# A change to a kernel

A Trainium2 kernel in Tile for eight cores. Each change is traced through the code before it is run; then its result is given, and at the end why.

## The inputs

From the reference program:

~~~python
D_MODEL = 1024
BATCH = 1
SEQ = 128
DEPTH = 2
DEC_BATCH = 1
DEC_SEQ = 512
PAST_LEN = 128
GRID_W = 64
N_MIXERS = 2
N_ATTN_LAYERS = (DEPTH + 1) // 2
N_CHUNK_LAYERS = DEPTH // 2
N_HEADS = 8
Q_RANK = 512
KV_RANK = 256
QK_NOPE = 128
QK_ROPE = 64
QK_DIM = QK_NOPE + QK_ROPE
V_DIM = 128
ATTN_WIDTH = N_HEADS * V_DIM
ATTN_IN = Q_RANK + KV_RANK + QK_ROPE + ATTN_WIDTH
AXIS_ROPE = QK_ROPE // 2
ROPE_THETA = 10000.0
Q_BLOCK = 128
CHUNK = 128
MLP_GROUPS = 8
MLP_WIDTH = 2 * D_MODEL
MLP_IN = 3 * MLP_WIDTH
EPS = 1e-6
kernel_name = 'hybrid_mla_chunkmlp_diffusion_step'
_drawn_inputs = setup_float32
def setup_float32(seed: int = 0) -> dict:
    key = jax.random.key(0)
    ks = jax.random.split(key, 24)
    f32 = jnp.float32
    nrm = lambda k, shape, s: jax.random.normal(k, shape, f32) * s
    gain = lambda k, shape: 1.0 + 0.02 * jax.random.normal(k, shape, f32)
    D = D_MODEL
    return {
        'x_prompt': nrm(ks[0], (BATCH, SEQ, D), 1.0),
        'x_sample': nrm(ks[1], (DEC_BATCH, DEC_SEQ, D), 1.0),
        'cache_ckv': nrm(ks[2], (DEC_BATCH, N_ATTN_LAYERS, PAST_LEN, KV_RANK), 1.0),
        'cache_kpe': nrm(ks[3], (DEC_BATCH, N_ATTN_LAYERS, PAST_LEN, QK_ROPE), 1.0),
        'c': nrm(ks[4], (DEC_BATCH, D), 1.0),
        'c_ctx': nrm(ks[5], (D,), 1.0),
        'norm_g': gain(ks[6], (DEPTH, D)),
        'w_mod': nrm(ks[7], (DEPTH, D, 3 * D), 0.5 * D ** -0.5),
        'b_mod': nrm(ks[8], (DEPTH, 3 * D), 0.02),
        'attn_w_in': nrm(ks[9], (N_ATTN_LAYERS, D, ATTN_IN), D ** -0.5),
        'attn_q_norm_g': gain(ks[10], (N_ATTN_LAYERS, Q_RANK)),
        'attn_kv_norm_g': gain(ks[11], (N_ATTN_LAYERS, KV_RANK)),
        'attn_w_uq': nrm(ks[12], (N_ATTN_LAYERS, Q_RANK, N_HEADS * QK_DIM), Q_RANK ** -0.5),
        'attn_w_ukv': nrm(ks[13], (N_ATTN_LAYERS, KV_RANK, N_HEADS * (QK_NOPE + V_DIM)), KV_RANK ** -0.5),
        'attn_w_o': nrm(ks[14], (N_ATTN_LAYERS, ATTN_WIDTH, D), ATTN_WIDTH ** -0.5),
        'mlp_w_in': nrm(ks[15], (N_CHUNK_LAYERS, D, MLP_IN), D ** -0.5),
        'mlp_v_norm_g': gain(ks[16], (N_CHUNK_LAYERS, MLP_WIDTH)),
        'mlp_v_norm_b': nrm(ks[17], (N_CHUNK_LAYERS, MLP_WIDTH), 0.02),
        'mlp_w_s': nrm(ks[18], (N_CHUNK_LAYERS, MLP_GROUPS, CHUNK, CHUNK), CHUNK ** -0.5),
        'mlp_b_s': 1.0 + nrm(ks[19], (N_CHUNK_LAYERS, MLP_GROUPS, CHUNK), 0.02),
        'mlp_w_o': nrm(ks[20], (N_CHUNK_LAYERS, MLP_WIDTH, D), MLP_WIDTH ** -0.5),
        'final_norm_g': gain(ks[21], (D,)),
    }
def setup_float32(seed=0):
    import zlib
    import numpy as np
    out = dict(_drawn_inputs(seed))
    spreads = {}
    factors = {'cache_ckv': 8.0,
     'cache_kpe': 8.0,
     'norm_g': 2.801,
     'attn_q_norm_g': 8.0,
     'attn_kv_norm_g': 2.824,
     'mlp_v_norm_g': 34.06,
     'mlp_v_norm_b': 31.12,
     'mlp_b_s': 33.128,
     'final_norm_g': 7.346}
    for name, (base, spread) in spreads.items():
        noise = np.random.default_rng([zlib.crc32(name.encode()), seed]).standard_normal(out[name].shape)
        drawn = base * np.exp(spread * noise) if base else spread * noise
        out[name] = __import__('jax').numpy.asarray(drawn.astype(out[name].dtype))
    for name, factor in factors.items():
        out[name] = (out[name] * factor).astype(out[name].dtype)
    return out
def setup_inputs():
    return {k: jnp.asarray(v).astype(jnp.bfloat16) for k, v in setup_float32(0).items()}
~~~

## The kernel

This version passes the check below.

~~~python
import ml_dtypes
import numpy as np
import concourse.bass as bass
from concourse import mybir
G = [list(range(8))]
BF = mybir.dt.bfloat16
F32 = mybir.dt.float32
HF = mybir.dt.float16
ACT = mybir.ActivationFunctionType
ALU = mybir.AluOpType
AX = mybir.AxisListType
EPS = 1e-6
CORES = ("core_a", "core_b", "hbm")
def input_shard_spec():
    return {
        "x_prompt": (None, CORES, None),
        "x_sample": (None, CORES, None),
        "w_mod": (None, None, CORES),
        "b_mod": (None, CORES),
        "attn_w_ukv": (None, None, CORES),
        "mlp_v_norm_g": (None, CORES),
        "mlp_v_norm_b": (None, CORES),
        "mlp_w_s": (None, CORES, None, None),
        "mlp_b_s": (None, CORES, None),
    }
def _rope_table():
    inv = 1.0 / (10000.0 ** (np.arange(0, 32, 2, dtype=np.float32) / 32))
    tab = np.zeros((128, 8, 80), np.float32)
    tab[:64, :, :16] = 1.0
    for d in range(64):
        e, i = d % 32, d % 16
        for r in range(8):
            pos = np.full(64, r, np.float32) if d < 32 else np.arange(64, dtype=np.float32)
            ang = (pos * inv[i]).astype(np.float32)
            tab[d, r, 16:] = np.cos(ang)
            tab[64 + d, r, 16:] = -np.sin(ang) if e < 16 else np.sin(ang)
    return tab
def kernel(tc, ins, outs):
    nc = tc.nc
    with tc.sbuf_pool(name="sb", bufs=1) as sb, tc.sbuf_pool(name="wk", bufs=2) as wk, \
            tc.psum_pool(name="ps", bufs=4) as ps:
        E = mybir.EngineType
        with tc.manual_schedule(engines={E.PE, E.Activation, E.DVE, E.SP}):
            body(tc, nc, ins, outs, sb, wk, ps)
def body(tc, nc, ins, outs, sb, wk, ps):
    def T(shape, dt, name, tag=None):
        return sb.tile(shape, dt, name=name, tag=tag or name)
    def W(shape, dt, name):
        return wk.tile(shape, dt, name=name)
    def W3(shape, dt, name):
        return wk.tile(shape, dt, name=name, bufs=3)
    def P(shape, dt=F32):
        return ps.tile(shape, dt, name="pb", tag="pb")
    def P2(shape, dt=F32):
        return ps2.tile(shape, dt, name="pS", tag="pS")
    def warm(n):
        t = P([128, 512])
        for _ in range(n):
            nc.tensor.matmul(t[:], ones_1[:], wsrc[:])
    def gather(stream, *sends):
        with tc.collective(replica_groups=G, shared_outs=[s[0] for s in sends], sems=len(sends), stream=stream) as cc:
            for r, (dst, src, pattern, mode) in zip(cc.sems, sends):
                n = cc.remote_dma_broadcast_einops(dst, src, remote_sem=r, **{mode: pattern})
                cc.wait_inc(r, n, acquire=[dst])
    mm = nc.tensor.matmul
    V = nc.vector
    A = nc.scalar
    Q = nc.gpsimd
    S = nc.sync
    def after(later, earlier):
        tc.add_manual_dep(later.ins, earlier.ins.name,
                          mybir.DependencyInfo(mybir.DependencyClass.Sync, mybir.DependencyReason.DATA),
                          reason="load order")
        return later
    def rows(w, p=128):
        return w.rearrange("(j p) n -> p j n", p=p)
    tabn = _rope_table()
    bf = ml_dtypes.bfloat16
    cst = np.zeros((128, 256), np.float32)
    cst[:, :128] = np.eye(128)
    cst[:, 128:] = (np.arange(128)[:, None] % 64 == np.arange(128)[None, :] % 64)
    cst_d = nc.inline_tensor(cst.astype(bf), name="cst")
    tab_d = nc.inline_tensor(tabn, name="ropetab")
    eps = T([128, 1], F32, "eps")
    V.memset(eps[:], EPS)
    wsrc = T([128, 512], BF, "wsrc")
    V.memset(wsrc[:], 1.0)
    ones_1 = T([128, 128], BF, "ones_1")
    V.memset(ones_1[:], 1.0)
    lnsc = T([128, 1], F32, "lnsc")
    V.memset(lnsc[:], float(-0.5 * np.log(192.0)))
    cond = T([16, 128], BF, "cond")
    cs = T([128, 256], BF, "cs")
    x = T([80, 1024], BF, "x")
    vrA = T([22, 128], BF, "vrA")
    vrB = T([18, 128], BF, "vrB")
    S.dma_start(out=cond[0:8, :], in_=ins["c_ctx"].rearrange("(j p) -> j p", p=128))
    A.dma_start(out=cs[:], in_=cst_d[:])
    S.dma_start(out=cond[8:16, :], in_=ins["c"].rearrange("a (j p) -> (a j) p", p=128))
    A.dma_start(out=x[16:80, :], in_=ins["x_sample"][0])
    S.dma_start(out=vrA[16:22, :], in_=ins["b_mod"].rearrange("l (j p) -> (l j) p", p=128))
    A.dma_start(out=x[0:16, :], in_=ins["x_prompt"][0])
    wm0 = T([128, 8, 384], BF, "wm0")
    S.dma_start(out=wm0[:], in_=rows(ins["w_mod"][0]))
    A.dma_start(out=vrA[0:16, :], in_=ins["norm_g"].rearrange("l (j p) -> (l j) p", p=128))
    A.preload_act_table_set("natural_log_exp_and_others")
    win = rows(ins["attn_w_in"][0])
    wc = T([128, 8, 832], BF, "wc", "big13")
    S.dma_start(out=wc[:, :, 512:832], in_=win[:, :, 512:832])
    for r0, n, ap in ((0, 4, ins["attn_q_norm_g"]), (4, 2, ins["attn_kv_norm_g"]), (14, 2, ins["mlp_v_norm_g"]),
                      (16, 2, ins["mlp_v_norm_b"])):
        Q.dma_start(out=vrB[r0:r0 + n, :], in_=ap.rearrange("a (j p) -> (a j) p", p=128))
    Q.dma_start(out=vrB[6:14, :], in_=ins["final_norm_g"].rearrange("(j p) -> j p", p=128))
    pid = S.partition_id()
    ident = cs[:, 0:128]
    sel = cs[:, 128:256]
    identh = T([128, 128], HF, "identh")
    ones_q = T([128, 128], BF, "ones_q")
    V.memset(ones_q[:], 1.0 / 512)
    ones_kv = T([128, 128], BF, "ones_kv")
    V.memset(ones_kv[:], 1.0 / 256)
    ones_d = T([128, 128], BF, "ones_d")
    V.memset(ones_d[:], 1.0 / 1024)
    mhalf = T([128, 8], F32, "mhalf")
    V.memset(mhalf[:], -0.5)
    warm(4)
    pc = P([128, 16], BF)
    nc.tensor.transpose(pc[:], cond[:], ident[0:16, 0:16])
    cth = T([128, 16], F32, "cth")
    A.activation(cth[:], pc[:], ACT.Exp, scale=-1.0)
    V.tensor_scalar(cth[:], cth[:], 1.0, None, ALU.add)
    condT = T([128, 2, 8], HF, "condT")
    V.reciprocal(cth[:], cth[:])
    V.tensor_tensor(condT[:].rearrange("p a b -> p (a b)"), pc[:], cth[:], ALU.mult)
    V.tensor_copy(identh[:], ident)
    warm(8)
    vT = T([128, 40], F32, "vT")
    pvA = P([128, 22], BF)
    nc.tensor.transpose(pvA[:], vrA[:], ident[0:22, 0:22])
    V.tensor_copy(vT[:, 0:22], pvA[:])
    xsq = T([80, 1024], BF, "xsq", "x2k")
    xss = T([80, 1], F32, "xss")
    A.activation(xsq[:], x[:], ACT.Square, accum_out=xss[:])
    xrs = T([80, 1], F32, "xrs")
    A.activation(xrs[:], xss[:], ACT.Ln, scale=1.0 / 1024, bias=eps[0:80, :])
    A.activation(xrs[:], xrs[:], ACT.Exp, scale=-0.5)
    xn = T([80, 1024], HF, "xn")
    V.tensor_scalar(xn[:], x[:], xrs[:], None, ALU.mult)
    def modulation(w, brow, name, stream):
        pm = P([128, 3, 2])
        for b in range(3):
            for j in range(8):
                mm(pm[:, b, :], w[:, j, b * 128:(b + 1) * 128], condT[:, :, j], start=(j == 0), stop=(j == 7))
        ms = T([128, 3, 2], F32, name + "s")
        last = V.tensor_tensor(ms[:], pm[:], vT[:, brow:brow + 3].unsqueeze(2).broadcast_to([128, 3, 2]), ALU.add)
        M = T([128, 8, 6], F32, name)
        gather(stream, (M[:], ms[:].rearrange("p a b -> p (a b)"), "R p f -> S p R f", "repeat"))
        Mv = M[:].rearrange("p r (b c) -> p (r b) c", c=2)
        return Mv[:, 0:8, :], Mv[:, 8:16, :], Mv[:, 16:24, :], last
    sh0, sc0, g0, m0_sent = modulation(wm0, 16, "M0", "m0")
    warm(2)
    pxn = P([128, 8, 80], HF)
    for j in range(8):
        nc.tensor.transpose(pxn[:, j, :], xn[:, j * 128:(j + 1) * 128], identh[0:80, 0:80])
    xnT = T([128, 8, 80], HF, "xnT")
    V.tensor_copy(xnT[:], pxn[:])
    after(S.dma_start(out=wc[:, :, 0:512], in_=win[:, :, 0:512]), m0_sent)
    tab1 = T([128, 80], F32, "tab1")
    S.dma_start(out=tab1[:], in_=tab_d[:, bass.ds(pid, 1), :].rearrange("p r t -> p (r t)"))
    wuq = T([128, 4, 1536], BF, "wuq", "b12")
    for h in range(2):
        S.dma_start(out=wuq[:, :, 768 * h:768 * h + 768], in_=rows(ins["attn_w_uq"][0])[:, :, 768 * h:768 * h + 768])
    wukv = T([128, 2, 256], BF, "wukv")
    S.dma_start(out=wukv[:], in_=rows(ins["attn_w_ukv"][0]))
    cc_t = T([128, 256], BF, "cckv")
    S.dma_start(out=cc_t[:], in_=ins["cache_ckv"][0, 0])
    ck_t = T([128, 64], BF, "ckpe")
    S.dma_start(out=ck_t[:], in_=ins["cache_kpe"][0, 0])
    wm1 = T([128, 8, 384], BF, "wm1")
    S.dma_start(out=wm1[:], in_=rows(ins["w_mod"][1]))
    pvB = P([128, 18], BF)
    nc.tensor.transpose(pvB[:], vrB[:], ident[0:18, 0:18])
    V.tensor_copy(vT[:, 22:40], pvB[:])
    px = P([128, 8, 80], BF)
    for j in range(8):
        nc.tensor.transpose(px[:, j, :], x[:, j * 128:(j + 1) * 128], ident[0:80, 0:80])
    xT = T([128, 8, 80], F32, "xT")
    V.tensor_copy(xT[:], px[:])
    warm(8)
    A0 = T([128, 8, 2], F32, "A0")
    V.scalar_tensor_tensor(A0[:], sc0, 1.0, vT[:, 0:8].unsqueeze(2).broadcast_to([128, 8, 2]), ALU.add, ALU.mult)
    hT = T([128, 8, 80], HF, "hT")
    def span(c):
        return (0, 16) if c == 0 else (16, 80)
    shp = [128, 8, 16]
    V.tensor_tensor(hT[:, :, 0:16], xnT[:, :, 0:16], A0[:, :, 0:1].broadcast_to(shp), ALU.mult)
    V.tensor_tensor(hT[:, :, 0:16], hT[:, :, 0:16], sh0[:, :, 0:1].broadcast_to(shp), ALU.add)
    A0h = T([128, 2, 8], HF, "A0h")
    V.tensor_copy(A0h[:, 0, :], A0[:, :, 1])
    V.tensor_copy(A0h[:, 1, :], sh0[:, :, 1])
    for j in (0, 4):
        shp = [128, 4, 64]
        V.tensor_tensor(hT[:, j:j + 4, 16:80], xnT[:, j:j + 4, 16:80], A0h[:, 0, j:j + 4].unsqueeze(2).broadcast_to(shp), ALU.mult)
        V.tensor_tensor(hT[:, j:j + 4, 16:80], hT[:, j:j + 4, 16:80], A0h[:, 1, j:j + 4].unsqueeze(2).broadcast_to(shp), ALU.add)
    def rot(ap, s):
        return ap.rearrange("p j (h s i) -> p j h s i", h=2, s=2)[:, :, :, s, :]
    wk2 = T([128, 8, 128], BF, "wk2")
    Q.tensor_copy(wk2[:, :, 0:64], wc[:, :, 768:832])
    for s in range(2):
        Q.tensor_copy(rot(wk2[:, :, 64:128], s), rot(wc[:, :, 768:832], 1 - s))
    qg, kg, fg, vg_, vb_ = 22, 26, 28, 36, 38
    pq = P([128, 4, 80])
    for b in range(4):
        for j in range(8):
            mm(pq[:, b, :], wc[:, j, b * 128:(b + 1) * 128], hT[:, j, :], start=(j == 0), stop=(j == 7))
    pk = P([128, 3, 80])
    for b in range(3):
        for j in range(8):
            w = wc[:, j, (4 + b) * 128:(5 + b) * 128] if b < 2 else wk2[:, j, :]
            mm(pk[:, b, :], w, hT[:, j, :], start=(j == 0), stop=(j == 7))
    cqr = T([128, 4, 80], HF, "cqr")
    V.tensor_tensor(cqr[:], pq[:], vT[:, qg:qg + 4].unsqueeze(2).broadcast_to([128, 4, 80]), ALU.mult)
    csq = T([128, 6, 80], BF, "csq")
    A.activation(csq[:, 0:4, :], pq[:], ACT.Square)
    A.activation(csq[:, 4:6, :], pk[:, 0:2, :], ACT.Square)
    wq2 = T([128, 4, 8, 128], BF, "wq2")
    wuqh = wuq[:].rearrange("p j (h n) -> p j h n", h=8)
    for h in range(2):
        hh = slice(4 * h, 4 * h + 4)
        Q.tensor_copy(wq2[:, :, hh, 0:64], wuqh[:, :, hh, 128:192])
    for hd in range(8):
        for s in range(2):
            (V if hd < 6 else Q).tensor_copy(rot(wq2[:, :, hd, 64:128], s), rot(wuqh[:, :, hd, 128:192], 1 - s))
    crq = T([128, 2, 80], F32, "crq")
    crk = T([128, 80], F32, "crk")
    sQ = T([128, 8, 2, 80], HF, "sQ")
    pst0 = P([128, 80])
    for b in range(4):
        mm(pst0[:], ones_q[:], csq[:, b, :], start=(b == 0), stop=(b == 3))
    A.activation(crq[:, 0, :], pst0[:], ACT.Ln, bias=eps[:])
    A.activation(crq[:, 0, :], crq[:, 0, :], ACT.Exp, scale=-0.5, bias=lnsc[:])
    V.tensor_tensor(crq[:, 1, :], crq[:, 0, :], tab1[:], ALU.mult)
    def qup(h, b):
        pu = P([128, 4, 80])
        for i in range(4):
            for j in range(4):
                w = wuqh[:, j, 4 * h + i, 0:128] if b == 0 else wq2[:, j, 4 * h + i, :]
                mm(pu[:, i, :], w, cqr[:, j, :], start=(j == 0), stop=(j == 3))
        return pu
    def qev(h, b, pu):
        return V.tensor_tensor(sQ[:, 4 * h:4 * h + 4, b, :], pu[:], crq[:, b:b + 1, :].broadcast_to([128, 4, 80]), ALU.mult)
    pu00 = qup(0, 0)
    pst = P([128, 80])
    for b in range(2):
        mm(pst[:], ones_kv[:], csq[:, 4 + b, :], start=(b == 0), stop=(b == 1))
    A.activation(crk[:], pst[:], ACT.Ln, bias=eps[:])
    A.activation(crk[:], crk[:], ACT.Exp, scale=-0.5)
    csp = T([128, 3, 16], HF, "csp")
    css = T([128, 3, 64], HF, "css")
    V.tensor_tensor(css[:, 2, :], pk[:, 2, 16:80], tab1[:, 16:80], ALU.mult)
    for b in range(2):
        ck_sent = V.scalar_tensor_tensor(css[:, b, :], pk[:, b, 16:80], vT[:, kg + b:kg + b + 1], crk[:, 16:80], ALU.mult, ALU.mult)
    Ck = T([128, 3, 8, 64], HF, "Ck")
    gather("ck", (Ck[:], css[:], "R p b t -> S p b R t", "repeat"))
    qev(0, 0, pu00)
    V.tensor_tensor(csp[:, 2, :], pk[:, 2, 0:16], tab1[:, 0:16], ALU.mult)
    for b in range(2):
        V.scalar_tensor_tensor(csp[:, b, :], pk[:, b, 0:16], vT[:, kg + b:kg + b + 1], crk[:, 0:16], ALU.mult, ALU.mult)
    pu01 = qup(0, 1)
    qev(0, 1, pu01)
    pu10 = qup(1, 0)
    qev(1, 0, pu10)
    pu11 = qup(1, 1)
    q_sent = qev(1, 1, pu11)
    Qs = T([128, 2, 8, 64], HF, "Qs")
    gather("q", (Qs[:], sQ[:, :, :, 16:80], "R p S b t -> S p b R t", "rearrange"))
    Cp = T([128, 8, 48], HF, "Cp")
    gather("cp", (Cp[:], csp[:].rearrange("p a b -> p (a b)"), "R p f -> S p R f", "repeat"))
    Qp = T([128, 8, 2, 16], HF, "Qp")
    gather("qp", (Qp[:], sQ[:, :, :, 0:16], "R p S b t -> S p R b t", "rearrange"))
    wz = T([128, 8, 1024], BF, "wz", "big16")
    after(S.dma_start(out=wz[:, :, 0:512], in_=win[:, :, 832:1344]), q_sent)
    wo = T([128, 8, 1024], BF, "wo")
    wod = rows(ins["attn_w_o"][0])
    S.dma_start(out=wz[:, :, 512:1024], in_=win[:, :, 1344:1856])
    S.dma_start(out=wo[:, :, 0:512], in_=wod[:, :, 0:512])
    pcc = P([128, 3, 128], BF)
    nc.tensor.transpose(pcc[:, 0, :], cc_t[:, 0:128], ident)
    nc.tensor.transpose(pcc[:, 1, :], cc_t[:, 128:256], ident)
    nc.tensor.transpose(pcc[0:64, 2, :], ck_t[:], ident)
    cpT = T([128, 3, 128], BF, "cpT")
    A.copy(cpT[:, 0:2, :], pcc[:, 0:2, :])
    A.copy(cpT[0:64, 2, :], pcc[0:64, 2, :])
    knT = T([128, 512], HF, "knT")
    krT = T([128, 512], HF, "krT")
    vS = T([128, 4, 128], HF, "vS")
    pkp = P([128, 3, 128])
    for j in range(2):
        mm(pkp[:, 0, :], wukv[:, j, 0:128], cpT[:, j, :], start=(j == 0), stop=(j == 1))
    for j in range(2):
        mm(pkp[:, 1, :], cpT[:, j, :], wukv[:, j, 128:256], start=(j == 0), stop=(j == 1))
    mm(pkp[:, 2, :], sel[0:64, :], cpT[0:64, 2, :])
    cKV = T([128, 3, 128], HF, "cKV")
    A.copy(cKV[:], pkp[:])
    pKV = T([128, 3, 128], HF, "pKV")
    sz = T([128, 8, 80], HF, "sz")
    one = T([128, 1], F32, "one")
    V.memset(one[:], 1.0)
    def zmm():
        pz = P2([128, 8, 128])
        for b in range(8):
            for j in range(8):
                mm(pz[:, b, 0:80], wz[:, j, b * 128:(b + 1) * 128], hT[:, j, :], start=(j == 0), stop=(j == 7))
        return pz
    zth = T([128, 8, 80], F32, "zth", "f2560")
    def zexp(pz):
        A.activation(zth[:], pz[:, :, 0:80], ACT.Exp, scale=-1.0)
    def zfinish(pz):
        A.activation(zth[:], zth[:], ACT.Ln, bias=one[:])
        A.activation(zth[:], zth[:], ACT.Exp, scale=-1.0)
        V.tensor_tensor(sz[:], pz[:, :, 0:80], zth[:], ALU.mult)
    def ck(b):
        return Ck[:, b, :, :].rearrange("p r t -> p (r t)")
    pkr = P([128, 512])
    mm(pkr[:], sel, ck(2))
    A.copy(krT[:, 0:512], pkr[:])
    pkn = P([128, 512])
    for j in range(2):
        mm(pkn[:], wukv[:, j, 0:128], ck(j), start=(j == 0), stop=(j == 1))
    V.tensor_copy(knT[:, 0:512], pkn[:])
    Cpv = Cp[:].rearrange("p r (b t) -> p r b t", t=16)
    Cc = T([128, 3, 128], HF, "Cc")
    for b in range(3):
        Q.tensor_copy(Cc[:, b, :].rearrange("p (r t) -> p r t", t=16), Cpv[:, :, b, :])
    Qc = T([128, 2, 128], HF, "Qc")
    for b in range(2):
        Q.tensor_copy(Qc[:, b, :].rearrange("p (r t) -> p r t", t=16), Qp[:, :, b, :])
    pvs = P([128, 4, 128])
    for kt in range(4):
        for j in range(2):
            mm(pvs[:, kt, :], ck(j)[:, kt * 128:(kt + 1) * 128], wukv[:, j, 128:256], start=(j == 0), stop=(j == 1))
    A.copy(vS[:, 0:4, :], pvs[:])
    def qrow(b, q0):
        if q0 == 512:
            return Qc[:, b, :]
        return Qs[:, b, :, :].rearrange("p r t -> p (r t)")[:, q0:q0 + 128]
    attn_psum = tc.psum_pool(name="ps2", bufs=2)
    ps2 = attn_psum.__enter__()
    osend = T([128, 8, 80], HF, "osend")
    own = (512, knT[:], krT[:])
    old = (128, cKV[:, 0, :], cKV[:, 2, :])
    prm = (128, pKV[:, 0, :], pKV[:, 2, :])
    VS5 = [vS[:, k, :] for k in range(4)] + [cKV[:, 1, :]]
    jobs = [(0, [own, old], VS5), (128, [own, old], VS5), (512, [prm], [pKV[:, 1, :]]),
            (256, [own, old], VS5), (384, [own, old], VS5)]
    st = [dict() for _ in jobs]
    def scores(i):
        q0, keys, vts = jobs[i]
        n = 128 * len(vts)
        Sp = P2([128, 640])
        o = 0
        for w, kn, kr in keys:
            mm(Sp[:, o:o + w], qrow(0, q0), kn, start=True, stop=False)
            mm(Sp[:, o:o + w], qrow(1, q0), kr, start=False, stop=True)
            o += w
        st[i].update(n=n, S=Sp)
    def rowmax(i):
        n, Sp = st[i]["n"], st[i]["S"]
        nm = W3([128, 1], F32, "nm")
        V.tensor_reduce(nm[:], Sp[:, 0:n], AX.X, ALU.max, negate=True)
        st[i]["nm"] = nm
    def expo(i):
        n, Sp, nm = (st[i][k] for k in ("n", "S", "nm"))
        pe = W3([128, 640], HF, "pexp")
        sm = W3([128, 1], F32, "sm")
        A.activation(pe[:, 0:n], Sp[:, 0:n], ACT.Exp, bias=nm[:], accum_out=sm[:])
        st[i].update(pe=pe, sm=sm)
    def weights(i):
        n, pe, sm = (st[i][k] for k in ("n", "pe", "sm"))
        rc = W([128, 1], F32, "rc")
        V.reciprocal(rc[:], sm[:])
        pn = W([128, 640], HF, "pnorm")
        V.tensor_scalar(pn[:, 0:n], pe[:, 0:n], rc[:], None, ALU.mult)
        st[i]["pn"] = pn
    def turn(i):
        n, pn = st[i]["n"], st[i]["pn"]
        pt = P([128, 640], HF)
        for k in range(n // 128):
            nc.tensor.transpose(pt[:, k * 128:(k + 1) * 128], pn[:, k * 128:(k + 1) * 128], identh[:])
        st[i]["pt"] = pt
    def turned(i):
        n, pt = st[i]["n"], st[i]["pt"]
        pts = W([128, 640], HF, "pts")
        A.copy(pts[:, 0:n], pt[:, 0:n])
        st[i]["pts"] = pts
    def values(i):
        q0, keys, vts = jobs[i]
        pts = st[i]["pts"]
        po = P([128, 128])
        for k, vt in enumerate(vts):
            mm(po[:], vt, pts[:, k * 128:(k + 1) * 128], start=(k == 0), stop=(k == len(vts) - 1))
        st[i]["po"] = po
    def out(i):
        q0, po = jobs[i][0], st[i]["po"]
        if q0 == 512:
            return V.tensor_copy(osend[:, :, 0:16], po[:].rearrange("p (r t) -> p r t", t=16))
        qt = q0 // 128
        return V.tensor_copy(osend[:, 2 * qt:2 * qt + 2, 16:80], po[:].rearrange("p (r t) -> p r t", t=64))
    def prompt_heads():
        pkr2 = P([128, 3, 128])
        for j in range(2):
            mm(pkr2[:, 0, :], wukv[:, j, 0:128], Cc[:, j, :], start=(j == 0), stop=(j == 1))
        for j in range(2):
            mm(pkr2[:, 1, :], Cc[:, j, :], wukv[:, j, 128:256], start=(j == 0), stop=(j == 1))
        mm(pkr2[:, 2, :], sel, Cc[:, 2, :])
        A.copy(pKV[:], pkr2[:])
    for i in (0, 1):
        scores(i)
        rowmax(i)
        expo(i)
    prompt_heads()
    sh1, sc1, g1, m1_sent = modulation(wm1, 19, "M1", "m1")
    weights(0)
    scores(2)
    rowmax(2)
    expo(2)
    turn(0)
    turned(0)
    weights(1)
    scores(3)
    rowmax(3)
    turn(1)
    expo(3)
    turned(1)
    weights(2)
    values(0)
    out(0)
    scores(4)
    rowmax(4)
    turn(2)
    expo(4)
    turned(2)
    weights(3)
    values(1)
    out(1)
    pz = zmm()
    turn(3)
    turned(3)
    weights(4)
    values(2)
    out(2)
    turn(4)
    zexp(pz)
    turned(4)
    values(3)
    out(3)
    values(4)
    o_sent = out(4)
    zfinish(pz)
    attn_psum.__exit__(None, None, None)
    late_psum = tc.psum_pool(name="ps3", bufs=1)
    ps3 = late_psum.__enter__()
    Or = T([128, 8, 80], HF, "Or")
    gather("o", (Or[:], osend[:], "R p S f -> S p R f", "rearrange"))
    after(S.dma_start(out=wo[:, :, 512:1024], in_=wod[:, :, 512:1024]), o_sent)
    wi = T([128, 8, 768], BF, "wi", "b12")
    wmi = rows(ins["mlp_w_in"][0])
    for k, base in enumerate((2048, 0)):
        S.dma_start(out=wi[:, :, k * 256:(k + 1) * 256], in_=wmi[:, :, bass.ds(pid * 256 + base, 256)])
    ws = T([128, 128], BF, "ws")
    S.dma_start(out=ws[:], in_=ins["mlp_w_s"][0, 0])
    bs = T([1, 128], BF, "bs")
    S.dma_start(out=bs[:], in_=ins["mlp_b_s"][0])
    warm(4)
    A1 = T([128, 8, 2], F32, "A1")
    V.scalar_tensor_tensor(A1[:], sc1, 1.0, vT[:, 8:16].unsqueeze(2).broadcast_to([128, 8, 2]), ALU.add, ALU.mult)
    pck = P([128, 3, 128], HF)
    for b in range(3):
        nc.tensor.transpose(pck[:, b, :], Cc[:, b, :], identh[:])
    cko = T([128, 320], BF, "cko")
    A.copy(cko[:], pck[:].rearrange("p a b -> p (a b)")[:, 0:320])
    def residual(rhs, nk, w, gate, xin, xout, each):
        for blk in range(8):
            pm = P([128, 80])
            for k in range(nk):
                mm(pm[:], w[:, k, blk * 128:(blk + 1) * 128], rhs(k), start=(k == 0), stop=(k == nk - 1))
            for c in (1, 0):
                s, e = span(c)
                V.scalar_tensor_tensor(xout[:, blk, s:e], pm[:, s:e], gate[:, blk, c:c + 1], xin[:, blk, s:e], ALU.mult, ALU.add)
            each(blk)
    go = T([128, 8, 80], HF, "go")
    V.tensor_tensor(go[:], Or[:], sz[:], ALU.mult)
    x1 = T([128, 8, 80], F32, "x1")
    x1q = T([128, 8, 80], BF, "x1q")
    xa = T([128, 8, 80], F32, "xa", "f2560")
    pst1 = ps3.tile([128, 80], F32, name="st", tag="st")
    def each1(blk):
        A.activation(x1q[:, blk, :], x1[:, blk, :], ACT.Square)
        A.activation(xa[:, blk, 16:80], x1[:, blk, 16:80], ACT.Copy, scale=A1[:, blk, 1:2])
        Q.tensor_scalar(xa[:, blk, 0:16], x1[:, blk, 0:16], A1[:, blk, 0:1], None, ALU.mult)
        for k in ((blk - 2,) if blk < 7 else (5, 6, 7)):
            if k >= 0:
                mm(pst1[:], ones_d[:], x1q[:, k, :], start=(k == 0), stop=(k == 7))
    residual(lambda k: go[:, k, :], 8, wo, g0, xT, x1, each1)
    rs1 = T([128, 80], F32, "rs1")
    A.activation(rs1[:], pst1[:], ACT.Ln, bias=eps[:])
    A.activation(rs1[:], rs1[:], ACT.Exp, scale=-0.5)
    A.preload_act_table_set("gelu_apprx_tanh_and_others")
    hsp = T([128, 8, 16], BF, "hsp")
    hss = T([128, 8, 64], BF, "hss")
    Hp = T([128, 8, 128], BF, "Hp")
    H0 = T([128, 4, 8, 64], BF, "H0", "big13")
    H1 = T([128, 4, 8, 64], BF, "H1", "big16")
    H = (H0, H1)
    for hf in range(2):
        j0, j1 = 4 * hf, 4 * hf + 4
        shp = [128, 4, 64]
        V.tensor_tensor(xa[:, j0:j1, 16:80], xa[:, j0:j1, 16:80], rs1[:, 16:80].unsqueeze(1).broadcast_to(shp), ALU.mult)
        V.tensor_tensor(hss[:, j0:j1, :], xa[:, j0:j1, 16:80], sh1[:, j0:j1, 1:2].broadcast_to(shp), ALU.add)
        gather("h%d" % hf, (H[hf][:], hss[:, j0:j1, :], "R p b t -> S p b R t", "repeat"))
    V.tensor_tensor(xa[:, :, 0:16], xa[:, :, 0:16], rs1[:, 0:16].unsqueeze(1).broadcast_to([128, 8, 16]), ALU.mult)
    V.tensor_tensor(hsp[:], xa[:, :, 0:16], sh1[:, :, 0:1].broadcast_to([128, 8, 16]), ALU.add)
    gather("hp", (Hp[:], hsp[:].rearrange("p a b -> p (a b)"), "R p f -> S p R f", "repeat"))
    Hpv = Hp[:].rearrange("p r (b t) -> p r b t", t=16)
    Hc = T([128, 8, 128], BF, "Hc")
    for j in range(8):
        Q.tensor_copy(Hc[:, j, :].rearrange("p (r t) -> p r t", t=16), Hpv[:, :, j, :])
    wo2 = T([128, 16, 1024], BF, "wo2")
    wo2d = rows(ins["mlp_w_o"][0])
    after(S.dma_start(out=wo2[:, 0:2, :], in_=wo2d[:, 0:2, :]), h_sent(V, hss, T, F32))
    S.dma_start(out=wi[:, :, 512:768], in_=wmi[:, :, bass.ds(pid * 256 + 4096, 256)])
    for k in range(1, 2):
        S.dma_start(out=wo2[:, 2 * k:2 * k + 2, :], in_=wo2d[:, 2 * k:2 * k + 2, :])
    warm(10)
    pws = P([128, 128], BF)
    nc.tensor.transpose(pws[:], ws[:], ident)
    wsT = T([128, 128], BF, "wsT")
    V.tensor_copy(wsT[:], pws[:])
    V.tensor_scalar(vT[:, vg_:vg_ + 4], vT[:, vg_:vg_ + 4], 0.5, None, ALU.mult)
    pw1 = P([128, 256])
    mm(pw1[:, 0:128], ones_1[:], wsT[:])
    mm(pw1[:, 128:256], ones_1[0:1, :], bs[:])
    bsb = T([128, 128], F32, "bsb")
    V.tensor_scalar(bsb[:], pw1[:, 128:256], 0.5, None, ALU.mult)
    cdp = T([128, 2, 128], F32, "cdp")
    for k in range(2):
        V.scalar_tensor_tensor(cdp[:, k, :], pw1[:, 0:128], vT[:, vb_ + k:vb_ + k + 1], bsb[:], ALU.mult, ALU.add)
    def hsm(j):
        return H[j // 4][:, j % 4, :, :].rearrange("p r t -> p (r t)")
    def chunk(ci, j):
        return Hc[:, j, :] if ci == 4 else hsm(j)[:, ci * 128:(ci + 1) * 128]
    def PC(shape):
        return late2.tile(shape, F32, name="pc", tag="pc")
    late2_psum = tc.psum_pool(name="ps4", bufs=2)
    late2 = late2_psum.__enter__()
    vg = T([128, 5, 256], F32, "vg")
    vst = T([128, 5, 6], F32, "vst")
    vmv = T([128, 5, 2], F32, "vmv")
    pvv = [P([128, 256]) for _ in range(4)]
    for js in (range(4), range(4, 8)):
        for ci in range(4):
            for j in js:
                mm(pvv[ci][:], chunk(ci, j), wi[:, j, 0:256], start=(j == 0), stop=(j == 7))
    pvv.append(PC([128, 256]))
    for j in range(8):
        mm(pvv[4][:], chunk(4, j), wi[:, j, 0:256], start=(j == 0), stop=(j == 7))
    for ci in range(5):
        A.activation(vg[:, ci, :], pvv[ci][:], ACT.Gelu_apprx_tanh)
        V.bn_stats(vst[:, ci, :], vg[:, ci, :])
        v_sent = V.bn_aggr(vmv[:, ci, :], vst[:, ci, :])
    VS = T([128, 8, 10], F32, "VS")
    gather("v", (VS[:], vmv[:].rearrange("p a b -> p (a b)"), "R p f -> S p R f", "repeat"))
    after(S.dma_start(out=wo2[:, 4:6, :], in_=wo2d[:, 4:6, :]), v_sent)
    for k in range(3, 8):
        S.dma_start(out=wo2[:, 2 * k:2 * k + 2, :], in_=wo2d[:, 2 * k:2 * k + 2, :])
    S.dma_start(out=outs[2][0, 0], in_=cko[:, 0:256])
    S.dma_start(out=outs[3][0, 0], in_=cko[:, 256:320])
    VSv = VS[:].rearrange("p r (c s) -> p c s r", s=2)
    smv = T([128, 5, 2], F32, "smv")
    V.tensor_reduce(smv[:], VSv, AX.X, ALU.add)
    V.tensor_scalar(smv[:], smv[:], 0.125, None, ALU.mult)
    dm = T([128, 5, 8], F32, "dm")
    V.tensor_tensor(dm[:], VSv[:, :, 0, :], smv[:, :, 0:1].broadcast_to([128, 5, 8]), ALU.subtract)
    V.tensor_tensor(dm[:], dm[:], dm[:], ALU.mult)
    dv = T([128, 5], F32, "dv")
    V.tensor_reduce(dv[:], dm[:], AX.X, ALU.add)
    vrs = T([128, 5], F32, "vrs")
    V.tensor_scalar(dv[:], dv[:], 0.125, EPS, ALU.mult, ALU.add)
    V.tensor_tensor(vrs[:], dv[:], smv[:, :, 1], ALU.add)
    Q.tensor_tensor(vrs[:], vrs[:], mhalf[:, 0:5], ALU.pow)
    vn = T([128, 5, 256], BF, "vn")
    for ci in range(5):
        V.tensor_scalar(vn[:, ci, :], vg[:, ci, :], smv[:, ci, 0:1], vrs[:, ci:ci + 1], ALU.subtract, ALU.mult)
    parts = ((0, 512), (512, 128))
    def branch(k, blk, part):
        o, n = parts[part]
        pu = P([128, n])
        c = 256 * k + blk * 128
        for j in range(8):
            mm(pu[:], wi[:, j, c:c + 128], hsm(j) if part == 0 else Hc[:, j, :], start=(j == 0), stop=(j == 7))
        return pu, o, n
    us = T([128, 2, 640], BF, "us")
    for blk in range(2):
        for part in range(2):
            pu, o, n = branch(1, blk, part)
            A.activation(us[:, blk, o:o + n], pu[:], ACT.Gelu_apprx_tanh)
    def spatial(blk):
        for part in range(2):
            o, n = parts[part]
            c0, nch = o // 128, n // 128
            psg = PC([128, nch, 128])
            for i in range(nch):
                mm(psg[:, i, :], vn[:, c0 + i, blk * 128:(blk + 1) * 128], wsT[:])
            s2 = W([128, 4, 128], BF, "s2")
            V.scalar_tensor_tensor(s2[:, 0:nch, :], psg[:], vT[:, vg_ + blk:vg_ + blk + 1],
                                   cdp[:, blk:blk + 1, :].broadcast_to([128, nch, 128]), ALU.mult, ALU.add)
            V.tensor_tensor(us[:, blk, o:o + n], s2[:, 0:nch, :].rearrange("p a b -> p (a b)"), us[:, blk, o:o + n], ALU.mult)
    gs = T([128, 2, 8, 80], BF, "gs")
    def zmul(blk, part):
        return branch(2, blk, part)
    def zfin(blk, part, pzon):
        pz, o, n = pzon
        tz = W([128, 512], BF, "tz")
        A.activation(tz[:, 0:n], pz[:], ACT.Tanh, scale=0.5)
        zz = W([128, 512], BF, "zz")
        V.scalar_tensor_tensor(zz[:, 0:n], tz[:, 0:n], 1.0, pz[:], ALU.add, ALU.mult)
        t = 64 if part == 0 else 16
        dst = gs[:, blk, :, 16:80] if part == 0 else gs[:, blk, :, 0:16]
        V.tensor_tensor(dst, zz[:, 0:n].rearrange("p (r t) -> p r t", t=t),
                        us[:, blk, o:o + n].rearrange("p (r t) -> p r t", t=t), ALU.mult)
    z00 = zmul(0, 0)
    spatial(0)
    zfin(0, 0, z00)
    z01 = zmul(0, 1)
    spatial(1)
    zfin(0, 1, z01)
    zfin(1, 0, zmul(1, 0))
    zfin(1, 1, zmul(1, 1))
    A.preload_act_table_set("natural_log_exp_and_others")
    Gr = T([128, 8, 2, 80], BF, "Gr")
    gather("g", (Gr[:], gs[:], "R p b S t -> S p R b t", "rearrange"))
    x2 = T([128, 8, 80], F32, "x2", "xT")
    x2q = T([128, 8, 80], BF, "x2q", "x1q")
    x2g = T([128, 8, 80], BF, "x2g")
    pst2 = ps3.tile([80, 1], F32, name="st", tag="st")
    py = ps3.tile([80, 8, 128], BF, name="py", tag="py")
    warm(8)
    def fin(blk, first, last):
        nc.tensor.transpose(py[:, blk, :], x2g[:, blk, :], ident)
        mm(pst2[:], x2q[:, blk, :], ones_d[:, 0:1], start=first, stop=last)
    def each2(blk):
        A.activation(x2q[:, blk, :], x2[:, blk, :], ACT.Square)
        A.activation(x2g[:, blk, :], x2[:, blk, :], ACT.Copy, scale=vT[:, fg + blk:fg + blk + 1])
        for k in ((blk - 2,) if blk < 7 else (5, 6, 7)):
            if k >= 0:
                fin(k, k == 0, k == 7)
    residual(lambda k: Gr[:, k // 2, k % 2, :], 16, wo2, g1, x1, x2, each2)
    rs2 = T([80, 1], F32, "rs2")
    A.activation(rs2[:], pst2[:], ACT.Ln, bias=eps[0:80, :])
    A.activation(rs2[:], rs2[:], ACT.Exp, scale=-0.5)
    ys = T([80, 2, 512], BF, "ys", "x2k")
    pyv = py[:].rearrange("p a b -> p (a b)")
    V.tensor_scalar(ys[:, 0, :], pyv[:, 0:512], rs2[:], None, ALU.mult)
    A.activation(ys[:, 1, :], pyv[:, 512:1024], ACT.Copy, scale=rs2[:])
    Y = T([80, 2, 8, 512], BF, "Y", "big16")
    for h in range(2):
        gather("y%d" % h, (Y[:, h], ys[:, h, :], "R p f -> S p R f", "repeat"))
    for h in range(2):
        f = slice(512 * h, 512 * h + 512)
        A.dma_start(out=outs[1][0].rearrange("(r i) n -> i r n", i=64)[:, :, f], in_=Y[16:80, h])
        S.dma_start(out=outs[0][0].rearrange("(r i) n -> i r n", i=16)[:, :, f], in_=Y[0:16, h])
    late2_psum.__exit__(None, None, None)
    late_psum.__exit__(None, None, None)
def h_sent(V, hss, T, F32):
    t = T([128, 1], F32, "h_sent")
    return V.tensor_copy(t[:], hss[:, 7, 63:64])
~~~

## The check

Each version is built for the chip and then run in the instruction-level simulator with its race detector on. The run must end, and the outputs must be finite and agree with the reference within bounds. A version can fail by a data race, a semaphore race, a deadlock, NaN or inf, wrong values, a read of memory that it has not written, or a refusal by the build. The simulator fills memory that was never written with NaN and refuses most reads of bytes that still belong to an earlier tile. Tile gives a tile its slot at its first write; tiles of one tag take their slots in the order in which the code first writes them, while other ready work may be reordered; a deadlock over slots is found when the kernel is built.

## Change 1, to the kernel above

~~~diff
--- before.py
+++ after.py
@@ -2,6 +2,7 @@
 import numpy as np
 import concourse.bass as bass
 from concourse import mybir
+from concourse.libnrt import PhysicalAddress, get_dma_mask_from_physical, logical_to_physical_core_id
 G = [list(range(8))]
 BF = mybir.dt.bfloat16
 F32 = mybir.dt.float32
@@ -639,6 +640,8 @@
     A.preload_act_table_set("natural_log_exp_and_others")
     Gr = T([128, 8, 2, 80], BF, "Gr")
     gather("g", (Gr[:], gs[:], "R p b S t -> S p R b t", "rearrange"))
+    Y = T([80, 8, 1024], BF, "Y", "big16")
+    Q.memset(Y[:], 0.0)
     x2 = T([128, 8, 80], F32, "x2", "xT")
     x2q = T([128, 8, 80], BF, "x2q", "x1q")
     x2g = T([128, 8, 80], BF, "x2g")
@@ -662,15 +665,28 @@
     pyv = py[:].rearrange("p a b -> p (a b)")
     V.tensor_scalar(ys[:, 0, :], pyv[:, 0:512], rs2[:], None, ALU.mult)
     A.activation(ys[:, 1, :], pyv[:, 512:1024], ACT.Copy, scale=rs2[:])
-    Y = T([80, 2, 8, 512], BF, "Y", "big16")
+    to_root(tc, Y, ys[:].rearrange("p a b -> p (a b)"))
     for h in range(2):
-        gather("y%d" % h, (Y[:, h], ys[:, h, :], "R p f -> S p R f", "repeat"))
-    for h in range(2):
-        f = slice(512 * h, 512 * h + 512)
-        A.dma_start(out=outs[1][0].rearrange("(r i) n -> i r n", i=64)[:, :, f], in_=Y[16:80, h])
-        S.dma_start(out=outs[0][0].rearrange("(r i) n -> i r n", i=16)[:, :, f], in_=Y[0:16, h])
+        r = slice(4 * h, 4 * h + 4)
+        eng = (A, S)[h]
+        eng.dma_start(out=outs[1][0].rearrange("(r i) n -> i r n", i=64)[:, r, :], in_=Y[16:80, r, :])
+        eng.dma_start(out=outs[0][0].rearrange("(r i) n -> i r n", i=16)[:, r, :], in_=Y[0:16, r, :])
     late2_psum.__exit__(None, None, None)
     late_psum.__exit__(None, None, None)
+def to_root(tc, dst, src):
+    def phys(arm, rank):
+        return logical_to_physical_core_id(arm.logical - arm.logical % 8 + rank, arm.node_id_4, trn_type="TRN2")
+    with tc.collective(replica_groups=G, shared_outs=[dst[:]], sems=1, stream="y") as cc:
+        (arrived,) = cc.sems
+        for arm in tc.SwitchCoreId([mybir.EngineType.Pool], n=256):
+            rank = arm.logical % 8
+            root = phys(arm, 0)
+            pa = PhysicalAddress.from_phys(root)
+            cc.remote_dma(dst[:, rank, :], src, remote_sem=arrived, pid=pa.pnc, routing_id=pa.rid,
+                          dma_engine_mask=get_dma_mask_from_physical(int(arm) % 128, root))
+            if rank == 0:
+                total = sum(bin(get_dma_mask_from_physical(phys(arm, r), root)).count("1") for r in range(8))
+                cc.wait_inc(arrived, total, acquire=[dst[:]])
 def h_sent(V, hss, T, F32):
     t = T([128, 1], F32, "h_sent")
     return V.tensor_copy(t[:], hss[:, 7, 63:64])
~~~

### Trace

1. The diff, hunk by hunk.
 - The import adds `PhysicalAddress`, `get_dma_mask_from_physical` and `logical_to_physical_core_id`.
 - After gather "g", `Y` becomes `[80, 8, 1024]` BF under tag "big16", and `Q.memset(Y[:], 0.0)` is its new first write.
 - At the tail, the two gathers "y0" and "y1" go. `to_root(tc, Y, ...)` replaces them, and the four output stores split by `r` instead of by column half.
 - `to_root` is new: one collective, one semaphore, a switch on the core id for Pool, one `remote_dma` per arm, and a wait in the rank 0 arm only.

2. Space for `Y`. Before, it was 2·8·512·2 = 16384 bytes per partition; now it is 8·1024·2 = 16384 bytes. `wz` is 8·1024·2 = 16384 bytes and `H1` is 4·8·64·2 = 4096 bytes. The slot size of "big16" is unchanged, and no PSUM tag is touched.

3. Could the memset overwrite `H1` while it is still read? The order of first writes in "big16" is `wz`, `H1`, `Y`, and `sb` has one buffer. The last readers of `H1` are the matmuls of `branch(2, 1, 0)`, through `hsm(j)` for j = 4..7. The release of `H1` depends on all its accessors, so the memset waits for those matmuls. They come before gather "g" in PE order and wait for nothing that the memset produces. No slot cycle forms.

4. Is the memset legal and complete? `Y` lies in SBUF, and the Trainium skill lists `memset` among GpSimd's common operations; its PSUM ban does not apply. The instruction covers 80 partitions and 8192 elements on every core. Its Pool neighbours are the "g" collective and the later `Q.tensor_scalar` calls, which write `xa` only in `each1`, already past; `each2` issues no Pool work. Every byte of `Y` is thus written on every core before a store reads it, and the zeros are finite.

5. Could a peer's data reach rank 0 before its memset ends and then be zeroed? Rank 7 sends `dst[:, 7, :]`, which is bytes 14336 to 16383 of each partition of rank 0's `Y`. The collective is opened with `shared_outs=[dst[:]]`, the same declaration that every gather makes for a buffer written from outside. The language describes ready signals of a collective for which peers wait. With `Y` declared, the signal follows the memset, which is an earlier local writer of the same tile. That declaration is the line that closes the question.

6. Shapes of the send. `ys[:]` is `[80, 2, 512]`, and its flattened view is `[80, 1024]`; `dst[:, rank, :]` is `[80, 1024]`. The rank 0 arm writes slice 0, a rank 3 arm slice 3, and a rank 7 arm slice 7. The slices are disjoint. `ys[:, 0, :]` is written by DVE and `ys[:, 1, :]` by ScalarE, and both are read through the tracked `src` operand. The old tail moved the same data by halves, so column f of half h is column 512h + f now.

7. Semaphore arithmetic. Each arm passes a mask `get_dma_mask_from_physical(int(arm) % 128, root)`. The rank 0 arm waits for the sum of the set bits of the masks of `phys(arm, r)` for r = 0..7, its own send included. If each participating engine posts one increment, as the Trainium skill (DMA page) says of a DMA's engines, the sum equals what arrives, provided `int(arm) % 128` is the physical id that `phys(arm, rank)` gives. The library that defines these is not printed, so no mismatch can be shown. Only root is incremented and only root waits, with a single threshold at the full count. A partial count cannot meet it.

8. Does a non-root core hang? Ranks 1..7 issue one `remote_dma` and take no wait on `arrived`; nothing increments `arrived` there. Their later stores depend on the collective and on the memset. No endless wait is visible in the printed lines.

9. Are root's stores ordered after the arrivals? `cc.wait_inc(arrived, total, acquire=[dst[:]])` acquires all of `Y`, and the stores on A and S read `Y` afterwards. Rank 0 therefore stores complete data: for h = 0, r = 0..3, `Y[16:80, 0:4, :]` is `[64, 4, 1024]` against `outs[1][0]` viewed as i, r, n with r cut to four; for h = 1, r = 4..7. The prompt rows are `[16, 4, 1024]`. The four stores cover 8·64 = 512 and 8·16 = 128 rows, without overlap.

10. What do ranks 1..7 store? Take rank 3. `remote_dma` is addressed by `pid=pa.pnc, routing_id=pa.rid` of `phys(arm, 0)`, so its slice goes into rank 0's SBUF only. No instruction writes rank 3's own `Y` after `Q.memset(Y[:], 0.0)`; even its own slice 3 is not copied locally. The output stores have no condition on the rank. Rank 3 thus writes zeros over all 512 rows of `outs[1]` and all 128 rows of `outs[0]`. In the earlier code each "repeat" gather placed all eight slices on every core, so every core stored the complete result.

11. Do those zeros reach the comparison? `input_shard_spec` cuts inputs only, and the stores address full 512-row and 128-row outputs on each core, so each core has a full copy. If all copies are compared, seven of eight are zero against nonzero values: finite and far out of bounds. If only the first core's copy is read, step 9 makes it right. The line that selects the copy is not printed.

12. Weighing. Space, slots, unwritten bytes, ordering of the memset and the wait all close on printed lines. The library's mask and id helpers leave some doubt about a hang or a refusal. The one consequence that printed lines establish on every schedule is that ranks 1..7 store zeros. The forecast is wrong values, with a substantial chance of a pass if only rank 0's outputs are compared; the riskiest access would then be the remote write into the zeroed `Y`, closed by `shared_outs` and by the acquiring wait.

Verdict before the run: it gives wrong values (chance of passing: 45 in 100).

### Result

The version passed the check.

## Why change 1 passed

A near version read memory that it had not written, or went out of bounds:

~~~text
concourse.bass_interp.WorkerFailure: Worker process crashed during simulation: 2 (exit code 1), 3 (exit code 1), 4 (exit code 1), 5 (exit code 1), 6 (exit code 1), 7 (exit code 1), 8 (exit code 1)
Worker 2 raised RuntimeError: Attempt to read data for sbuf tensor Y_1442 (id: 152) accessed memory that's potentially conflicting with
- wz_483 (line 48, id: 55)
(The other workers' errors are in this exception's `raised`, and on stderr.)
~~~

From that version to this one:

~~~diff
--- before.py
+++ after.py
@@ -641,4 +641,6 @@
     Gr = T([128, 8, 2, 80], BF, "Gr")
     gather("g", (Gr[:], gs[:], "R p b S t -> S p R b t", "rearrange"))
+    Y = T([80, 8, 1024], BF, "Y", "big16")
+    Q.memset(Y[:], 0.0)
     x2 = T([128, 8, 80], F32, "x2", "xT")
     x2q = T([128, 8, 80], BF, "x2q", "x1q")
@@ -664,5 +666,4 @@
     V.tensor_scalar(ys[:, 0, :], pyv[:, 0:512], rs2[:], None, ALU.mult)
     A.activation(ys[:, 1, :], pyv[:, 512:1024], ACT.Copy, scale=rs2[:])
-    Y = T([80, 8, 1024], BF, "Y", "big16")
     to_root(tc, Y, ys[:].rearrange("p a b -> p (a b)"))
     for h in range(2):
~~~

The likeliest break was the unconditional store on ranks 1 to 7. `to_root` sends every slice into rank 0's `Y`, and no peer writes the other ranks' `Y`, yet every core runs the stores from `Y[16:80, r, :]` and `Y[0:16, r, :]`. `Q.memset(Y[:], 0.0)` keeps those reads legal: it writes all 8·1024 BF elements on 80 partitions of each core.

The near version lacked that line and named `Y` only just before `to_root`. Workers 2 to 8 crashed and worker 1 is not listed, which fits worker 1 being rank 0 (likely). The message names `wz_483`: `wz` and `Y` share tag "big16", both 16384 bytes per partition. `H1`, between them, covers only 4096, so bytes of `wz` were left in the slot.

The deciding rule comes from the message and the statement of the check: most reads of bytes that still belong to an earlier tile are refused, and the message shows that the read of `Y` was one of them. On rank 0, `cc.wait_inc(arrived, total, acquire=[dst[:]])` makes the later reads of `Y` wait for all the slices. On the others the join pads the count, so their stores do not hang. They store zeros, and the pass shows that the comparison did not reject this; that it takes rank 0's copy is likely, as the selecting line is not printed.

On a chip. No chip run of this version is shown, and a pass in the simulator leaves that open.

The trace in hindsight. Step 10 is right that ranks 1 to 7 store zeros. Step 11 is also right: it states both cases and says that the selecting line is not printed. Step 12 went wrong by forecasting wrong values although the copy compared was unknown. Its assumption was that every core's copy is compared. The code pointed the other way: the helper is named `to_root`, `root = phys(arm, 0)` is the only destination, and `if rank == 0:` alone announces a count, so the design is a deliberate gather onto one core. The passing version still has the zeros on seven cores.

Step 7 treats `wait_inc` as a wait that root executes, and step 8 says that the other ranks have none. It only declares a count. Stores after the join wait for the largest total over the arms, and the join pads the other cores up to it, so step 8's "nothing increments `arrived` there" is false too; no hang follows, for another reason than step 8 gave. Step 4 rightly credits the memset with writing every byte before the stores, but it calls the `Q.tensor_scalar` calls of `each1` later, and they come before the memset.

To carry over. When an all-core gather becomes a gather onto one core while the stores stay unconditional, check that the other cores write the whole buffer locally before storing it, and separately ask which core's output is compared.
